# A change to a kernel

A Trainium2 kernel in Tile for eight cores. Each change is traced through the code before it is run; then its result is given, and at the end why.

## The inputs

From the reference program:

~~~python
D_MODEL = 2048
BATCH = 1
SEQ = 256
DEPTH = 2
MLA_HEADS = 8
MLA_NOPE = 128
MLA_ROPE = 64
MLA_V = 128
MLA_Q_LORA = 512
MLA_KV_LORA = 256
MLA_WIDTH = MLA_HEADS * MLA_V
ROPE_THETA = 10000.0
SSM_WIDTH = D_MODEL // 4
SSM_GROUP = 16
SSM_GROUPS = SSM_WIDTH // SSM_GROUP
SSM_STATE = 64
DIL_WIDTH = D_MODEL // 4
DIL_HEAD_DIM = 64
DIL_HEADS = DIL_WIDTH // DIL_HEAD_DIM
DIL_PATTERNS = ((128, 1), (512, 4), (2048, 16))
BLOCK = 128
MIX_WIDTH = MLA_WIDTH + SSM_WIDTH + DIL_WIDTH
IN_SPLITS = (MLA_Q_LORA, MLA_KV_LORA, MLA_ROPE, SSM_WIDTH, DIL_WIDTH, DIL_WIDTH, DIL_WIDTH)
IN_WIDTH = sum(IN_SPLITS)
D_FF = ((8 * D_MODEL + 3 * 256 - 1) // (3 * 256)) * 256
NORM_EPS = 1e-6
kernel_name = "hymba_mla_s5_dilated_hybrid"
~~~

The reference program's inputs, by name, type and shape, before any split over the cores:

~~~text
x: bfloat16 [1, 256, 2048]
g_mix: bfloat16 [2, 2048]
w_in: bfloat16 [2, 2048, 2880]
g_q: bfloat16 [2, 512]
w_uq: bfloat16 [2, 512, 1536]
g_kv: bfloat16 [2, 256]
w_ukv: bfloat16 [2, 256, 2048]
a_re: bfloat16 [2, 32, 64]
a_im: bfloat16 [2, 32, 64]
b_re: bfloat16 [2, 32, 64, 16]
b_im: bfloat16 [2, 32, 64, 16]
c_re: bfloat16 [2, 32, 16, 64]
c_im: bfloat16 [2, 32, 16, 64]
d_skip: bfloat16 [2, 32, 16]
log_dt: bfloat16 [2, 32]
w_glu: bfloat16 [2, 512, 1024]
b_glu: bfloat16 [2, 1024]
g_out_mla: bfloat16 [2, 1024]
g_out_ssm: bfloat16 [2, 512]
g_out_dil: bfloat16 [2, 512]
w_o: bfloat16 [2, 2048, 2048]
g_ffn: bfloat16 [2, 2048]
w_gate: bfloat16 [2, 2048, 5632]
w_up: bfloat16 [2, 2048, 5632]
w_down: bfloat16 [2, 5632, 2048]
g_final: bfloat16 [2048]
~~~

## The kernel

This version passes the check below. Parts that the changes do not touch are left out, as marked.

~~~python
import math
import ml_dtypes
import numpy as np
import concourse.bass as bass
from concourse import mybir
A8 = ("core_a", "core_b", "hbm")
G = [list(range(8))]
BF = mybir.dt.bfloat16
HF = mybir.dt.float16
F32 = mybir.dt.float32
Alu = mybir.AluOpType
Act = mybir.ActivationFunctionType
AX = mybir.AxisListType
S = 256
NEG = -1.0e30
MAGIC = 12582912.0
EPS = 1e-6
def input_shard_spec():
    return {
        "w_uq": (None, None, A8),
        "w_ukv": (None, None, A8),
        "a_re": (None, A8, None),
# ... lines 23 to 40 left out
    cols, off = [], {}
    def put(name, arr):
        a = np.zeros((128, arr.shape[1]), np.float64)
        a[: arr.shape[0]] = arr
        off[name] = (sum(c.shape[1] for c in cols), arr.shape[1])
        cols.append(a)
# ... lines 47 to 79 left out
def kernel(tc, ins, outs):
    nc = tc.nc
    V, A, PE, GP, SY = nc.vector, nc.scalar, nc.tensor, nc.gpsimd, nc.sync
# ... lines 83 to 103 left out
    DVE_ET = mybir.EngineType.DVE
    with ExitStack() as es:
# ... lines 106 to 111 left out
        def ps(shape, dt=F32, name="pst"):
            n = int(np.prod(shape[1:]))
            full = pp.tile([128, 512 if dt == F32 else 1024], dt, name=name, tag="ps")
            v = full[0 : shape[0], 0:n]
            if len(shape) == 3:
                v = v.rearrange("p (a b) -> p a b", a=shape[1])
            return v
        TAGB = {"f1": 5, "rst": 3, "b5": 14, "row": 2, "rowb": 4, "acct": 2}
        def t(shape, dt=BF, name="wt", bufs=1, pool=None, tag=None):
            return (pool or ap).tile(shape, dt, name=name, tag=tag or name, bufs=TAGB.get(tag, bufs))
        def f1(name):
            return t([128, 256], F32, name, tag="f1")
        def b5(name, p=128, dt=HF):
            return t([p, 256], dt, name, tag="b5")
        def bc(v, n):
            return v.unsqueeze(1).to_broadcast([v.shape[0], n, v.shape[1]])
        ld = GP.dma_start
        xt = [t([128, 2048], BF, f"xt{i}", tag=f"T{i}") for i in range(2)]
        for i in range(2):
# ... lines 131 to 139 left out
        A.dma_start(out=T0[:], in_=ins["g_mix"][0, :].rearrange("(k p) -> k p", p=128))
        TA = t([36, 128], BF, "TA", pool=cp)
        LD = t([36, 2], BF, "LD", pool=cp)
        V.memset(TA[:], 0.0)
        A.dma_start(out=LD[32:36, :], in_=ins["log_dt"].rearrange("l (j g) -> (l j) g", j=2))
        GP.dma_start(out=TA[0:4, :], in_=ins["a_im"].rearrange("l (j g) n -> (l j) (g n)", j=2))
        GP.dma_start(out=TA[4:8, :], in_=ins["a_re"].rearrange("l (j g) n -> (l j) (g n)", j=2))
        blob = t([128, blob_np.shape[1]], BF, "blob", pool=cp)
        blobm = t([128, 264], BF, "blobm", pool=cp)
        blobh = t([128, blobh_np.shape[1]], HF, "blobh", pool=cp)
        inflight, gates = [], []
        def wload(out, in_, depth=3):
            d = SY.dma_start(out=out, in_=in_)
            while gates:
                tc.add_manual_dep(
                    d.ins, gates.pop().ins.name,
                    mybir.DependencyInfo(mybir.DependencyClass.Sync, mybir.DependencyReason.DATA), reason="gate",
                )
            if len(inflight) >= depth:
                tc.add_manual_dep(
                    d.ins, inflight[-depth].ins.name,
                    mybir.DependencyInfo(mybir.DependencyClass.Sync, mybir.DependencyReason.DATA), reason="pace",
                )
            inflight.append(d)
        def load_win(l):
            def src(base, n):
                return ins["w_in"][l, :, bass.ds(pid_s * n + base, n)].rearrange("(k p) c -> p k c", p=128)
            wA = t([128, 16, 104], BF, "wA", pool=wp)
            wB = t([128, 16, 128], BF, "wB", pool=wp)
            wC = t([128, 16, 128], BF, "wC", pool=wp)
            dep = 3 if l else 5
            wload(wB[:, :, 0:64], src(832, 64), 9)
            wload(wB[:, :, 64:128], src(1344, 64), 9)
            if l == 0:
                wload(blobm[:], blobm_d[:, :], dep)
            a_ = src(0, 104)
            for h in range(2):
                wload(wA[:, 8 * h : 8 * h + 8, :], a_[:, 8 * h : 8 * h + 8, :], dep)
            wload(wC[:, :, 64:128], src(1856, 64), dep)
            wload(wC[:, :, 0:64], src(2368, 64), dep)
            if l == 0:
                wload(blob[:], blob_d[:, :], dep)
                wload(blobh[:], blobh_d[:, :], dep)
            return wA, wB, wC
        win = [load_win(0), None]
        T1 = t([16, 128], BF, "T1", pool=cp)
        V.memset(T1[:], 0.0)
        tio = t([128, 256], F32, "tio", pool=cp)
        GP.iota(tio[:], [[1, 256]], base=0, channel_multiplier=0, allow_small_or_imprecise_dtypes=True)
        bt = t([128, 2, 2, 2, 16], BF, "bt", pool=cp)
        def ld_b(l):
            for i, nm in enumerate(("b_re", "b_im")):
                ld(out=bt[:, l, i], in_=ins[nm][l].rearrange("(j g) n p -> (g n) j p", j=2))
# ... lines 193 to 205 left out
        ld(out=oht[:], in_=oh_d[:, bass.ds(pid_g, 1)])
        smask = t([104, 4], BF, "smask", pool=cp)
        ld(out=smask[:], in_=smask_d[bass.ds(pid_g, 1), :, :].rearrange("o p c -> (o p) c"))
        selt = t([32, 132], BF, "selt", pool=cp)
        ld(out=selt[:], in_=sel_d[:, :])
        hlm = t([4, 1], F32, "hlm", pool=cp)
        ld(out=hlm[:], in_=hlm_d[:, :])
# ... lines 213 to 217 left out
        V.memset(halfpi[:], math.pi / 2)
        magic = t([128, 1], F32, "magic", pool=cp)
        V.memset(magic[:], MAGIC)
        def table(name):
            A.preload_act_table_set(name)
        LNEXP, EXPTANH, SILU = "natural_log_exp_and_others", "exp_and_others", "silu_and_others"
        def warm(n):
            p = ps([128, 256])
            for _ in range(n):
                PE.matmul(p, ones[:, 0:128], ones[:], start=True, stop=True)
        wq_t = t([104, 5, 256], BF, "wqs", pool=wp)
        wk_t = t([104, 4, 256], BF, "wks", pool=wp)
        GP.memset(wq_t[:, 4, :], 0.0)
        GP.memset(wk_t[:, 0, :], 0.0)
        GP.memset(wk_t[:, 3, :], 0.0)
        def gate(ins_):
            inflight.clear()
            gates.append(ins_)
        def load_attn(l):
            wq, wk = wq_t, wk_t
            dep = 8
            uq = ins["w_uq"]
            for d0, s0, n in ((0, 0, 192), (192, 160, 32), (224, 128, 32)):
                wload(wq[:, 0:4, d0 : d0 + n], uq[l, 0:416, s0 : s0 + n].rearrange("(s p) c -> p s c", p=104), dep)
                wload(wq[0:96, 4, d0 : d0 + n], uq[l, 416:512, s0 : s0 + n], dep)
            wload(wk[96:104, 0, :], ins["w_ukv"][l, 0:8, :], dep)
            wload(wk[:, 1:3, :], ins["w_ukv"][l, 8:216, :].rearrange("(s p) c -> p s c", p=104), dep)
            wload(wk[0:40, 3, :], ins["w_ukv"][l, 216:256, :], dep)
            return {"q": wq, "kv": wk}
        def load_glu(l, w):
            wg = t([128, 4, 128], BF, "wglu", pool=wp)
            for h in range(2):
                wload(
                    wg[:, :, h * 64 : (h + 1) * 64],
                    ins["w_glu"][l, :, bass.ds(pid_s * 64 + 512 * h, 64)].rearrange("(q a) c -> q a c", a=4), 8,
                )
            w["glu"] = wg
        def load_wo(l, w, between=()):
            between = list(between)
            def small(n=2):
                for _ in range(min(n, len(between))):
                    between.pop(0)()
            wo = t([128, 8, 256], BF, "wo", pool=wp)
            wod = t([128, 4, 256], BF, "wod", pool=wp)
            wos = t([128, 4, 256], BF, "wos", pool=wp)
            wload(wod[:], ins["w_o"][l, 1536:2048, :].rearrange("(q a) c -> q a c", a=4), 3 if l else 6)
            small()
            for h in range(2):
                small()
                wload(
                    wo[:, 4 * h : 4 * h + 4, :],
                    ins["w_o"][l, 512 * h : 512 * h + 512, :].rearrange("(k p) c -> p k c", p=128), 3 if l else 6,
                )
            wload(wos[:], ins["w_o"][l, 1024:1536, :].rearrange("(q a) c -> q a c", a=4), 3 if l else 6)
            small(9)
            w["o"], w["od"], w["os"] = wo, wod, wos
        def alloc_a():
            return [t([128, 16, 256], BF, nm + "0", pool=wp) for nm in ("w_gate", "w_up")]
        def load_a(l, ws, p0, p1, depth=3):
            for p_ in range(p0, p1):
                g, k = p_ // 4, p_ % 4 * 4
                wload(
                    ws[g][:, k : k + 4, :],
                    ins[("w_gate", "w_up")[g]][l, k * 128 : (k + 4) * 128, 0:256].rearrange("(k p) c -> p k c", p=128), depth,
                )
        def alloc_b():
            return [t([128, 16, 448], BF, nm + "1", pool=wp) for nm in ("w_gate", "w_up")]
        def load_b(l, ws, k0, k1, depth):
            for k in range(k0, k1, 2):
                for nm, w in zip(("w_gate", "w_up"), ws):
                    wload(
                        w[:, k : k + 2, :],
                        ins[nm][l, k * 128 : (k + 2) * 128, 256:704].rearrange("(k p) c -> p k c", p=128), depth,
                    )
# ... lines 292 to 311 left out
        B = [t([128, 8, 256], BF, f"B{i}", pool=rp) for i in range(10)]
# ... lines 313 to 317 left out
        def sq_v(i, lo, hi, c):
            x_ = xt[i][:, lo:hi]
            V.scalar_tensor_tensor(junk2[:, lo:hi], x_, 1.0, x_, Alu.mult, Alu.mult, accum_out=ss0[:, i, c : c + 1])
        def sq_a(i, lo, hi, c):
            A.activation(out=junk[:, lo:hi], in_=xt[i][:, lo:hi], func=Act.Square, accum_out=ss0[:, i, c : c + 1])
        z4 = lambda n, pool=cp: t([128, 4], F32, n, pool=pool)
        edt, are, rd, r4, th, f0r, f0, f0a, s1, c1 = [
            z4("q_" + n) for n in ("edt", "are", "rd", "r", "th", "f0r", "f0", "f0a", "s1", "c1")
        ]
# ... lines 327 to 333 left out
        GM = t([128, 16], F32, "GM", pool=cp)
        GA = t([128, 36], F32, "GA", pool=cp)
# ... lines 336 to 345 left out
        A.activation(out=edt[:], in_=GA[:, 32:36], func=Act.Exp)
# ... lines 347 to 349 left out
        A.activation(out=rs0[:], in_=ssum[:], func=Act.Ln, scale=1.0 / 2048, bias=eps[:])
        A.activation(out=rs0[:], in_=rs0[:], func=Act.Exp, scale=-0.5)
# ... lines 352 to 359 left out
        V.tensor_sub(f0[:], th[:], f0r[:])
        V.scalar_tensor_tensor(f0a[:], f0[:], -1.0, f0[:], Alu.mult, Alu.max)
        A.activation(out=r4[:], in_=rd[:], func=Act.Exp)
        TWOPI = 2 * math.pi * (1 - 1e-7)
        SINT = "trig_and_small"
        table(SINT)
        A.activation(out=s1[:], in_=f0[:], func=Act.Sin, scale=TWOPI)
        A.activation(out=c1[:], in_=f0a[:], func=Act.Sin, scale=-TWOPI, bias=halfpi[:])
        hT0 = lambda k: B[8 + k // 8][:, k % 8, :].bitcast(HF)
        for kq in range(8):
            tp = ps([128, 2, 256])
            for kk in range(2):
                k = kq * 2 + kk
                for i in range(2):
                    PE.matmul(
                        tp[:, kk, i * 128 : (i + 1) * 128], xt[i][:, k * 128 : (k + 1) * 128], D0[:, i, :],
                        start=True, stop=True,
                    )
            k = kq * 2
            if kq in (2, 4, 6):
                for kk in range(2):
                    A.activation(out=hT0(k + kk), in_=tp[:, kk, :], func=Act.Copy, scale=GM[:, k + kk : k + kk + 1])
            else:
                V.tensor_tensor(
                    B[8 + k // 8][:, k % 8 : k % 8 + 2, :].bitcast(HF), tp,
                    GM[:, k : k + 2].unsqueeze(2).to_broadcast([128, 2, 256]), Alu.mult,
                )
            if kq == 0:
# ... lines 388 to 392 left out
        V.tensor_copy(identht[:], ident)
        identh = identht[:]
        def tables(l):
            rr = t([128, 2, 256], F32, f"s_rr{l}", pool=cp)
            cs = t([128, 2, 256], HF, f"s_cos{l}", pool=cp)
            sn = t([128, 2, 256], HF, f"s_sin{l}", pool=cp)
            angs = []
            for j in range(2):
                J = slice(2 * l + j, 2 * l + j + 1)
                fr, rn = f1("s_fr"), f1("s_rn")
                A.activation(out=fr[:], in_=tio[:], func=Act.Copy, scale=f0[:, J])
                A.activation(out=rn[:], in_=fr[:], func=Act.Identity, bias=magic[:])
                V.scalar_tensor_tensor(fr[:], rn[:], -MAGIC, fr[:], Alu.add, Alu.subtract)
                angs.append((fr, rn))
            for j in range(2):
                fr, rn = angs[j]
                A.activation(out=rn[:], in_=fr[:], func=Act.Abs)
                A.activation(out=cs[:, j, :], in_=rn[:], func=Act.Sin, scale=-TWOPI, bias=halfpi[:])
                A.activation(out=sn[:, j, :], in_=fr[:], func=Act.Sin, scale=-TWOPI)
                J = slice(2 * l + j, 2 * l + j + 1)
                (V if l else GP).tensor_scalar(rr[:, j, :], tio[:], 0.0, r4[:, J], Alu.mult, Alu.add)
            (V if l else GP).memset(rr[:, :, 0:1], 0.0)
            return dict(rr=rr, cs=cs, sn=sn)
        cre, cim = z4("q_cre"), z4("q_cim")
        def zoh():
            nr, ni, t1, t2 = [t([128, 4], F32, f"s_z{i}") for i in range(4)]
            V.tensor_mul(nr[:], r4[:], c1[:])
            V.tensor_mul(ni[:], r4[:], s1[:])
            V.tensor_scalar_add(nr[:], nr[:], -1.0)
            V.tensor_mul(t1[:], nr[:], are[:])
            V.tensor_mul(t2[:], ni[:], GA[:, 0:4])
            V.tensor_add(cre[:], t1[:], t2[:])
            V.tensor_mul(cre[:], cre[:], den[:])
            V.tensor_mul(t1[:], ni[:], are[:])
            V.tensor_mul(t2[:], nr[:], GA[:, 0:4])
            V.tensor_sub(cim[:], t1[:], t2[:])
            V.tensor_mul(cim[:], cim[:], den[:])
        def mats_b(l):
            J = slice(2 * l, 2 * l + 2)
            wide = lambda c: c[:, J].unsqueeze(1).unsqueeze(3).to_broadcast([128, 2, 2, 16])
            pq = t([128, 2, 2, 2, 16], F32, "s_pq")
            bb = t([128, 2, 2, 16], F32, "s_bb")
            V.tensor_tensor(pq[:, 0], bt[:, l], wide(cre), Alu.mult)
            V.tensor_tensor(pq[:, 1], bt[:, l], wide(cim), Alu.mult)
            V.tensor_sub(bb[:, 0], pq[:, 0, 0], pq[:, 1, 1])
            V.tensor_add(bb[:, 1], pq[:, 1, 0], pq[:, 0, 1])
            bx = t([128, 2, 8, 16], HF, "s_bx")
            bm = cst("bmask")
            for i in range(2):
                V.tensor_tensor(
                    bx[:, i].rearrange("p (j a) c -> p j a c", j=2),
                    bb[:, i].unsqueeze(2).to_broadcast([128, 2, 4, 16]),
                    bm.rearrange("p (j a) -> p j a", j=2).unsqueeze(3).to_broadcast([128, 2, 4, 16]),
                    Alu.mult,
                )
            return bx
        def mats_bt(l, d, bx):
            bp = ps([64, 4, 128], HF)
            for i in range(2):
                for j in range(2):
                    PE.transpose(
                        bp[:, 2 * i + j, :], bx[:, i, 4 * j : 4 * j + 4, :].rearrange("p a b -> p (a b)"), identh
                    )
            BT = t([64, 4, 128], HF, f"s_BT{l}", pool=cp)
            V.tensor_copy(BT[:], bp)
            d["BT"] = BT
        def mats_c(l):
            cx = t([64, 2, 256], BF, "s_cx")
            for i in range(2):
                V.tensor_tensor(
                    cx[:, i, :].rearrange("p (a b) -> p a b", a=4),
                    bc(ct[:, l, i, :], 4),
                    cst("cmask", 64).rearrange("p (a b) -> p a b", a=4),
                    Alu.mult,
                )
            return cx
        def mats_ct(l, d, cx):
            cps = ps([128, 4, 64], BF)
            for i in range(2):
                for j in range(2):
                    PE.transpose(cps[:, 2 * i + j, :], cx[:, i, j * 128 : (j + 1) * 128], ident[0:64, 0:64])
            CT = t([128, 3, 2, 64], BF, f"s_CT{l}", pool=cp)
            for v, (i, sg) in enumerate(((0, 1.0), (0, -1.0), (1, -1.0))):
                V.tensor_scalar_mul(CT[:, v], cps[:, 2 * i : 2 * i + 2, :], sg)
            d["CT"] = CT
        def cst(name, p=128):
            b_, of = (blobh, offh) if name in offh else (blobm, offm) if name in offm else (blob, off)
            o, n = of[name]
            return b_[0:p, o : o + n]
        zoh()
        ssm = [tables(0), None]
        GP.dma_start(out=T1[8:10, 0:64], in_=ins["g_out_ssm"][:, :])
        GP.dma_start(out=T1[12:14, 0:64], in_=ins["g_out_dil"][:, :])
        GP.dma_start(out=T1[10:12, :], in_=ins["g_out_mla"][:, :])
        GP.dma_start(out=T1[14:16, 0:64], in_=ins["d_skip"].rearrange("l g p -> l (g p)"))
        gfin = t([128, 256], BF, "gfin", pool=cp)
        gc_own = t([104, 2], F32, "gc_own", pool=cp)
        R = {
            "cg": B[0][0:104].bitcast(HF), "yse": B[6][:, 0:4].bitcast(HF), "sg": B[7][:, 0:4].bitcast(HF), "dg": B[2][:, 0:4].bitcast(HF),
            "mg": B[3][:].bitcast(HF), "xg0": B[4][:], "xg1": B[5][:],
            "hg0": B[0][:], "hg1": B[1][:], "hg2": B[2][:], "hg3": B[3][:], "hg4": B[6][:], "hgh": B[7][:, 0:4],
            "nx0": B[8][:].bitcast(HF), "nx1": B[9][:].bitcast(HF), "fg0": B[4][:], "fg1": B[5][:],
        }
        for nm, shp, dt_ in (
            ("cst", [32, 256], BF), ("dst", [8, 512], BF), ("mst", [8, 256], BF),
            ("xst", [8, 256], BF), ("nst", [8, 256], BF), ("fs0", [128, 8, 1], F32), ("fs1", [128, 8, 1], F32),
        ):
            R[nm] = t(shp, dt_, "r_" + nm, pool=rp)[:]
        SETS = [
            ["cg", "cst", "yse", "dg", "mg", "dst", "mst", "sg", "xg0", "xg1", "xst"],
            ["hg0", "hg1", "hg2", "hg3", "hg4", "hgh"],
            ["nx0", "nx1", "nst"],
            ["fs0", "fg0", "fs1", "fg1"],
        ]
        def rstd_bc(st, selcol, K, name, lnv=None):
            p = ps([128, 256])
            PE.matmul(p, ones[0:8, 0:128], st[0:8, :], start=True, stop=True)
            lnv = f1("lnv") if lnv is None else lnv
            A.activation(out=lnv[:], in_=p, func=Act.Ln, scale=1.0 / 2048, bias=eps[:])
            o = t([128, 256], F32, name, tag="rst")
            A.activation(out=o[:], in_=lnv[:], func=Act.Exp, scale=-0.5)
            return o
        identf = t([128, 128], F32, "identf", pool=cp)
        GT = t([128, 16], F32, "GT", pool=cp)
# ... lines 517 to 519 left out
        st_ = []
        st_.append(lambda: SY.dma_start(out=T1[2:6, :], in_=ins["g_ffn"].rearrange("l (k p) -> (l k) p", p=128)))
        st_.append(lambda: SY.dma_start(out=T1[0:2, :], in_=ins["g_mix"][1, bass.ds(pid_s * 256, 256)].rearrange("(k p) -> k p", p=128)))
        for h in range(2):
            st_.append(lambda h=h: SY.dma_start(out=T1[6:8, h * 64 : (h + 1) * 64], in_=ins["b_glu"][:, bass.ds(pid_s * 64 + 512 * h, 64)]))
        wat = load_attn(0)
        load_glu(0, wat)
# ... lines 527 to 536 left out
        for l in range(2):
            if True:
                state = {}
                def open_set(i):
                    if "es" in state:
                        state.pop("es").close()
                    if i is None:
                        return
                    st = state["es"] = ExitStack()
                    names = SETS[i]
                    cc = st.enter_context(
                        tc.collective(replica_groups=G, shared_outs=[R[n] for n in names], sems=len(names))
                    )
                    state["cc"], state["sem"] = cc, dict(zip(names, cc.sems))
                def bcast(nm, src, pat="R p f -> S p R f"):
                    kw = {}
                    if nm in ("yse", "sg", "dg", "hgh"):
                        pat, kw = "R (p a) f -> S (R p) a f", {"sizes": {"a": 4}}
                    cc, sem, dst = state["cc"], state["sem"], R[nm]
                    inc = cc.remote_dma_broadcast_einops(dst, src, remote_sem=sem[nm], repeat=pat, **kw)
                    cc.wait_inc(sem[nm], inc, acquire=[dst])
                open_set(0)
                def sumrow(nm, srcs, rows=128, eng=None):
                    p = ps([1, 256])
                    for i, s_ in enumerate(srcs):
                        PE.matmul(p, ones[0:rows, 0:1], s_, start=(i == 0), stop=(i == len(srcs) - 1))
                    row = t([1, 256], BF, "row_" + nm, tag="rowb")
                    if eng is None:
                        A.activation(out=row[:], in_=p, func=Act.Copy)
                    else:
                        eng.tensor_copy(row[:], p)
                    bcast(nm, row[:], "R p f -> S (R p) f")
                hk = (lambda k: R["nx%d" % (k % 2)][:, k // 2, :]) if l else hT0
                korder = [2 * r for r in range(8)] + [2 * r + 1 for r in range(8)]
                if l == 0:
                    korder = list(range(16))
                wA, wB, wC = win[l]
                def proj(w, M):
                    p = ps([M, 256])
                    for i, k in enumerate(korder):
                        PE.matmul(p, w[:, k, :], hk(k), start=(i == 0), stop=(i == 15))
                    return p
                def evac(p, M, name):
                    o = b5(name, M)
                    if l == 0:
                        V.tensor_copy(o[:], p)
                    else:
                        V.tensor_mul(o[:], p, rsx[0:M, :])
                    return o
                def proj_part(p, w, lo, hi):
                    r = []
                    for i in range(lo, hi):
                        k = korder[i]
                        r.append(PE.matmul(p, w[:, k, :], hk(k), start=(i == 0), stop=(i == 15)))
                    return r[0]
                sd = ssm[l]
                pC = ps([128, 256])
                if l == 0:
                    pB, cp_ = ps([128, 256]), ps([104, 256])
                    proj_part(pB, wB, 0, 8)
                else:
                    gate(proj_part(pC, wC, 0, 8))
                    wat = load_attn(1)
                    load_glu(1, wat)
# ... lines 601 to 603 left out
                if l == 1:
                    p = ps([128, 256])
                    PE.matmul(p, ones[0:8, 0:128], R["nst"][0:8, :], start=True, stop=True)
                    lnx = f1("lnx")
                    A.activation(out=lnx[:], in_=p, func=Act.Ln, scale=1.0 / 2048, bias=eps[:])
                    V.tensor_sub(lnx[:], lnx[:], lnrf[:])
                    rsx = t([128, 256], F32, "rsx", tag="rst")
                    A.activation(out=rsx[:], in_=lnx[:], func=Act.Exp, scale=-0.5)
                    rsx2 = t([4, 256], F32, "rsx2", tag="row")
                    A.activation(out=rsx2[:], in_=lnx[0:4, :], func=Act.Exp, scale=-1.0)
                proj_part(pB, wB, 8, 16)
                tB = evac(pB, 128, "tB")
                if l == 0:
                    bx0 = mats_b(0)
                    proj_part(cp_, wA, 0, 8)
                proj_part(cp_, wA, 8, 16)
                if l == 0:
                    gcp = ps([104, 2])
                    for l_ in range(2):
                        PE.matmul(gcp[:, l_ : l_ + 1], Tg[:, l_, :], oht[:], start=True, stop=True)
                    V.tensor_copy(gc_own[:], gcp)
                cm = b5("cm", 104)
                sqc = b5("sqc", 104, BF)
                def latent():
                    if l == 0:
                        V.tensor_scalar_mul(cm[:], cp_, gc_own[:, 0:1])
                    else:
                        V.scalar_tensor_tensor(cm[:], cp_, gc_own[:, 1:2], rsx[0:104, :], Alu.mult, Alu.mult)
                    bcast("cg", cm[:])
                latent()
                if l == 0:
                    A.activation(out=sqc[:], in_=cp_, func=Act.Square)
                rowp = ps([4, 256])
                chi = t([4, 256], BF, "chi", tag="rowb")
                if l == 0:
                    mats_bt(0, sd, bx0)
                    mats_ct(0, sd, mats_c(0))
                    PE.matmul(rowp, smask[:], sqc[:], start=True, stop=True)
                    A.activation(out=chi[:], in_=rowp, func=Act.Copy)
                    proj_part(pC, wC, 0, 8)
                buv = t([128, 4, 512], HF, "buv", tag="T1")
                bu = buv[:, 0:2, :]
                for i in range(2):
                    p = ps([128, 2, 256])
                    for j in range(2):
                        PE.matmul(p[:, j, :], sd["BT"][:, 2 * i + j, :], tB[0:64, :], start=True, stop=True)
                    pf = p.rearrange("p a b -> p (a b)")
                    if l and i:
                        V.tensor_copy(bu[:, i, :], pf)
                    else:
                        A.activation(out=bu[:, i, :], in_=pf, func=Act.Copy)
                if l:
                    A.activation(out=sqc[:], in_=cp_, func=Act.Square)
                    proj_part(pC, wC, 8, 12)
                    PE.matmul(rowp, smask[:], sqc[:], start=True, stop=True)
                    proj_part(pC, wC, 12, 16)
                else:
                    proj_part(pC, wC, 8, 16)
                csf = sd["cs"][:].rearrange("p a b -> p (a b)")
                snf = sd["sn"][:].rearrange("p a b -> p (a b)")
                rrf = sd["rr"][:].rearrange("p a b -> p (a b)")
                pa = t([128, 4, 512], HF, "pa", tag="T0")
                vv = buv[:, 2:4, :]
                gg = t([128, 2, 512], HF, "gg", tag="T2")
                pb = t([128, 4, 512], HF, "pb", tag="T0")
                if l:
                    V.tensor_mul(pa[:, 0, :], bu[:, 0, :], csf)
                if l == 1:
                    pr_ = t([4, 256], F32, "prow", tag="row")
                    V.tensor_mul(pr_[:], rowp, rsx2[:])
                    rowp = pr_[:]
                    A.activation(out=chi[:], in_=rowp, func=Act.Copy)
                else:
                    table(LNEXP)
                    crow = t([4, 256], BF, "crow", tag="rowb")
                    V.scalar_tensor_tensor(crow[:], chi[:], hlm[:], rowp, Alu.mult, Alu.add)
                    bcast("cst", crow[:], "R p f -> S (R p) f")
                if l == 0:
                    V.tensor_mul(pa[:, 0, :], bu[:, 0, :], csf)
                V.tensor_mul(pa[:, 1, :], bu[:, 1, :], snf)
                V.tensor_add(vv[:, 0, :], pa[:, 0, :], pa[:, 1, :])
                if l:
                    crow = t([4, 256], BF, "crow", tag="rowb")
                    V.scalar_tensor_tensor(crow[:], chi[:], hlm[:], rowp, Alu.mult, Alu.add)
                    bcast("cst", crow[:], "R p f -> S (R p) f")
                V.tensor_mul(pa[:, 3, :], bu[:, 0, :], snf)
                V.tensor_mul(pa[:, 2, :], bu[:, 1, :], csf)
                V.tensor_sub(vv[:, 1, :], pa[:, 2, :], pa[:, 3, :])
                cg = R["cg"]
                wq, wk = wat["q"], wat["kv"]
                qn, qp, kn, kr = [b5(n) for n in ("qn", "qp", "kn", "kr")]
                warm(8 if l else 2)
                ka_p = ps([128, 2, 256])
                PE.matmul(ka_p[:, 0, :], cst("e1", 104), cg[:, 7, :], start=True, stop=True)
                PE.matmul(ka_p[:, 1, :], cst("e2", 104), cg[:, 7, :], start=True, stop=True)
                kaE = t([128, 2, 256], HF, "kaE")
                A.activation(out=kaE[:], in_=ka_p, func=Act.Copy)
                k1, k2 = b5("k1"), b5("k2")
                GP.tensor_mul(k1[:], kaE[:, 0, :], cst("cosk"))
                GP.tensor_mul(k2[:], kaE[:, 1, :], cst("sink"))
                GP.tensor_add(kr[:], k1[:], k2[:])
                qk_p = ps([128, 2, 256])
                qp_p, qn_p = qk_p[:, 0, :], qk_p[:, 1, :]
                kn_p = ps([128, 256])
                for i in range(5):
                    PE.matmul(qp_p, wq[:, i, 128:256], cg[:, i, :], start=(i == 0), stop=(i == 4))
                qpE = b5("qpE")
                A.activation(out=qpE[:], in_=qp_p, func=Act.Copy)
                GP.tensor_mul(qp[:], qpE[:], cst("trigq"))
                for i in range(5):
                    PE.matmul(qn_p, wq[:, i, 0:128], cg[:, i, :], start=(i == 0), stop=(i == 4))
                A.activation(out=qn[:], in_=qn_p, func=Act.Copy)
                for i in range(4):
                    PE.matmul(kn_p, wk[:, i, 0:128], cg[:, 4 + i, :], start=(i == 0), stop=(i == 3))
                V.tensor_tensor_scan(gg[:, 0, :], rrf, vv[:, 0, :], 0.0, Alu.mult, Alu.add)
                tC = evac(pC, 128, "tC")
                V.tensor_tensor_scan(gg[:, 1, :], rrf, vv[:, 1, :], 0.0, Alu.mult, Alu.add)
                rkr = ps([128, 260])
                rc_p = rkr[:, 256:260].rearrange("p (a b) -> p a b", a=2)
                PE.matmul(rkr[:, 0:256], selt[:, 0:128], R["cst"], start=True, stop=True)
                for i in range(2):
                    PE.matmul(rc_p[:, i, :], R["cst"][:, i * 128 : (i + 1) * 128], selt[:, 128:130], start=True, stop=True)
                lnk = t([128, 260], F32, "lnk")
                A.activation(out=lnk[:], in_=rkr, func=Act.Ln, bias=eps[:])
                rkv = t([128, 260], F32, "rkv")
                A.activation(out=rkv[:], in_=lnk[:], func=Act.Exp, scale=-0.5)
                rc = rkv[:, 256:260].rearrange("p (a b) -> p a b", a=2)
                table(EXPTANH)
                V.tensor_mul(pb[:, 0, :], gg[:, 0, :], csf)
                V.tensor_mul(kn[:], kn_p, rkv[:, 0:256])
                rqs = t([128, 2], F32, "rqs")
                V.tensor_scalar_mul(rqs[:], rc[:, :, 0], 192 ** -0.5)
                V.tensor_mul(pb[:, 2, :], gg[:, 0, :], snf)
                V.tensor_mul(pb[:, 1, :], gg[:, 1, :], snf)
                V.tensor_mul(pb[:, 3, :], gg[:, 1, :], csf)
                dp = ps([128, 2, 64], HF)
                for i in range(2):
                    PE.transpose(dp[:, i, :], tC[0:64, i * 128 : (i + 1) * 128], identh[0:64, 0:64])
                vd = t([128, 2, 64], HF, "vd")
                A.activation(out=vd[:], in_=dp, func=Act.Copy)
                dmh, dml = cst("dmh"), cst("dml")
                sp_d = []
                for i in range(2):
                    N, mo = 128 * (i + 1), 128 * i
                    s_ = ps([128, N])
                    PE.matmul(s_, ident, dmh[:, mo : mo + N], start=True, stop=False)
                    PE.matmul(s_, ident, dml[:, mo : mo + N], start=False, stop=False)
                    PE.matmul(s_, tB[64:128, i * 128 : (i + 1) * 128], tC[64:128, 0:N], start=False, stop=True)
                    sp_d.append((s_, N))
                def softmax_max(sp, scale, name):
                    nms = []
                    for i, (s_, N) in enumerate(sp):
                        nm = t([128, 1], F32, name + "_m", bufs=2)
                        V.reduce_max(nm[:], s_, AX.X)
                        if isinstance(scale, float):
                            V.tensor_scalar_mul(nm[:], nm[:], -scale)
                        else:
                            V.tensor_scalar(nm[:], nm[:], scale[i], -1.0, Alu.mult, Alu.mult)
                        nms.append(nm)
                    return nms
                def softmax_exp(sp, nms, scale, name):
                    prs = []
                    for i, (s_, N) in enumerate(sp):
                        pr = b5(name + "_p")
                        sm_ = t([128, 1], F32, name + "_s", bufs=2)
                        sc = scale if isinstance(scale, float) else scale[i]
                        A.activation(out=pr[:, 0:N], in_=s_, func=Act.Exp, scale=sc, bias=nms[i][:], accum_out=sm_[:])
                        prs.append((pr, N, sm_))
                    return prs
                def softmax_div(prs):
                    for pr, N, sm_ in prs:
                        V.reciprocal(sm_[:], sm_[:])
                        V.tensor_scalar_mul(pr[:, 0:N], pr[:, 0:N], sm_[:])
                def transposed(prs, name):
                    pt = ps([128, 3, 128], HF)
                    for i, (pr, N, _) in enumerate(prs):
                        for kb in range(N // 128):
                            PE.transpose(pt[:, i + kb, :], pr[:, kb * 128 : (kb + 1) * 128], identh)
                    o = t([128, 3, 128], HF, name + "_pT")
                    V.tensor_copy(o[:], pt)
                    return o
                def pv(o_ps, v0, v1, pT):
                    PE.matmul(o_ps[:, 0:128], v0, pT[:, 0, :], start=True, stop=True)
                    PE.matmul(o_ps[:, 128:256], v0, pT[:, 1, :], start=True, stop=False)
                    PE.matmul(o_ps[:, 128:256], v1, pT[:, 2, :], start=False, stop=True)
                sp_m = []
                mm = cst("mmask")
                for i in range(2):
                    N = 128 * (i + 1)
# ... lines 793 to 890 left out
                def rstd_f(p, n, name):
                    lnv = f1("lnv")
                    A.activation(out=lnv[:], in_=p, func=Act.Ln, scale=1.0 / n, bias=eps[:])
                    o = t([128, 256], F32, name, tag="rst")
                    A.activation(out=o[:], in_=lnv[:], func=Act.Exp, scale=-0.5)
                    return o
                def rstd_y(st, n, name):
                    p = ps([128, 256])
                    PE.matmul(p, ones[0:8, 0:128], st[0:8, :], start=True, stop=True)
                    return rstd_f(p, n, name)
                acc = t([128, 2, 256], F32, "acc", tag="acct")
                last = []
                def wo_half(p, w_, src, m):
                    n = w_.shape[1]
                    for k in range(n):
                        mm_ = PE.matmul(
                            p[:, m, :], w_[:, k, m * 128 : (m + 1) * 128], src[:, k, :], start=(k == 0), stop=(k == n - 1)
                        )
                        last.append(mm_)
                def wo_acc(p, rs, prev):
                    tmp = t([128, 2, 256], F32, "tm2")
                    V.tensor_tensor(tmp[:], p, bc(rs, 2), Alu.mult)
                    V.tensor_add(acc[:], prev, tmp[:])
# ... lines 914 to 968 left out
                def rfget():
                    return rstd_bc(R["xst"], 2, 8, "rf", lnrf)
                warm(1)
                pw = [ps([128, 256]) for _ in range(4)]
                def wsl(g, k, i):
                    c = 0 if i < 2 else 1
                    return wcols[c][g][:, k, (i - 2 * c) * 128 : (i - 2 * c) * 128 + 128]
# ... lines 976 to 993 left out
                for i in range(5):
                    if i < 2:
                        pg, pu = pw[2 * i], pw[2 * i + 1]
                    else:
                        pg, pu = ps([128, 256]), ps([128, 256])
                        if i == 2:
                            for k in range(16):
                                for lst, p_ in ((0, pg), (1, pu)):
                                    PE.matmul(p_, wsl(lst, k, i), hx(k), start=(k == 0), stop=(k == 15))
                        else:
                            for lst, p_ in ((0, pg), (1, pu)):
                                for k in range(16):
# ... lines 1006 to 1011 left out
                    V.tensor_mul(u_[:], pu, rf[:])
                    held.append((f"hg{i}", s_, u_))
                    if i >= 2:
                        for nm_, a_, b_ in held:
                            h_ = b5("f_h", dt=BF)
                            V.tensor_mul(h_[:], a_[:], b_[:])
                            bcast(nm_, h_[:])
                        held = []
# ... lines 1020 to 1026 left out
                th_ = f1("f_th")
                V.tensor_mul(th_[:], ph, rf[:])
                sh = b5("f_sh")
                A.activation(out=sh[64:128, :], in_=th_[0:64, :], func=Act.Silu)
                hh = b5("f_hh", dt=BF)
                V.tensor_mul(hh[64:128, :], sh[64:128, :], th_[64:128, :])
                bcast("hgh", hh[64:128, :])
                if l == 0:
                    bx = mats_b(1)
                    cx = mats_c(1)
                    table(SINT)
                    ssm[1] = tables(1)
                table(LNEXP)
                open_set(2 + l)
                pieces = [(wd[i][:], R[f"hg{i}"]) for i in range(5)] + [(wd["h"][:], R["hgh"])]
                if l == 0:
                    xn_ = t([128, 2, 256], F32, "xo", bufs=2)
                    xsh = xs[:].bitcast(HF)
                    for m in range(2):
                        pdn = ps([128, 256])
                        for pi, (w_, h_) in enumerate(pieces):
                            for r in range(w_.shape[1]):
                                PE.matmul(
                                    pdn, w_[:, r, m * 128 : (m + 1) * 128], h_[:, r, :],
                                    start=(pi == 0 and r == 0), stop=(pi == 5 and r == 3),
                                )
                        V.tensor_add(xn_[:, m, :], xm[:, m, :], pdn)
                        V.scalar_tensor_tensor(
                            xsh[:, m, :], xn_[:, m, :], GT[:, m : m + 1], rf[:], Alu.mult, Alu.mult
                        )
                        bcast(f"nx{m}", xsh[:, m, :])
                        if m == 0:
                            mats_bt(1, ssm[1], bx)
                            mats_ct(1, ssm[1], cx)
                        A.activation(out=sqx[:, m, :], in_=xn_[:, m, :], func=Act.Square)
                    pB = ps([128, 256])
                    for r in range(8):
                        PE.matmul(pB, win[1][1][:, 2 * r, :], R["nx0"][:, r, :], start=(r == 0), stop=False)
                    cp_ = ps([104, 256])
                    for r in range(8):
                        PE.matmul(cp_, win[1][0][:, 2 * r, :], R["nx0"][:, r, :], start=(r == 0), stop=False)
                    sumrow("nst", [sqx[:, 0, :], sqx[:, 1, :]])
                    xo = xn_
                    wd = {}
                else:
                    xmT = t([128, 2, 256], F32, "xmT", tag="acct")
                    for i in range(2):
# ... lines 1074 to 1077 left out
                    for i in range(2):
                        p = ps([128, 256])
                        for pi, (w_, h_) in enumerate(pieces):
                            for r in range(w_.shape[1]):
                                PE.matmul(
                                    p, h_[:, r, i * 128 : (i + 1) * 128], w_[:, r, :],
                                    start=(pi == 0 and r == 0), stop=(pi == 5 and r == 3),
                                )
                        xf = f1("xf")
# ... lines 1087 to 1104 left out
~~~

## The check

Each version is built for the chip and then run in the instruction-level simulator with its race detector on. The run must end, and the outputs must be finite and agree with the reference within bounds. A version can fail by a data race, a semaphore race, a deadlock, NaN or inf, wrong values, a read of memory that it has not written, or a refusal by the build. The simulator fills memory that was never written with NaN and refuses most reads of bytes that still belong to an earlier tile. Tile gives a tile its slot at its first write; tiles of one tag take their slots in the order in which the code first writes them, while other ready work may be reordered; a deadlock over slots is found when the kernel is built.

## Change 1, to the kernel above

~~~diff
--- before.py
+++ after.py
@@ -168,15 +168,20 @@
             wB = t([128, 16, 128], BF, "wB", pool=wp)
             wC = t([128, 16, 128], BF, "wC", pool=wp)
             dep = 3 if l else 5
-            wload(wB[:, :, 0:64], src(832, 64), 9)
-            wload(wB[:, :, 64:128], src(1344, 64), 9)
+            def cols(w, d0, base, n):
+                a_ = src(base, n)
+                for h in range(2 if l else 1):
+                    k0, k1 = (8 * h, 8 * h + 8) if l else (0, 16)
+                    wload(w[:, k0:k1, d0 : d0 + n], a_[:, k0:k1, :], dep)
+            cols(wB, 0, 832, 64)
+            cols(wB, 64, 1344, 64)
             if l == 0:
                 wload(blobm[:], blobm_d[:, :], dep)
             a_ = src(0, 104)
             for h in range(2):
                 wload(wA[:, 8 * h : 8 * h + 8, :], a_[:, 8 * h : 8 * h + 8, :], dep)
-            wload(wC[:, :, 64:128], src(1856, 64), dep)
-            wload(wC[:, :, 0:64], src(2368, 64), dep)
+            cols(wC, 64, 1856, 64)
+            cols(wC, 0, 2368, 64)
             if l == 0:
                 wload(blob[:], blob_d[:, :], dep)
                 wload(blobh[:], blobh_d[:, :], dep)
@@ -227,9 +232,9 @@
                 PE.matmul(p, ones[:, 0:128], ones[:], start=True, stop=True)
         wq_t = t([104, 5, 256], BF, "wqs", pool=wp)
         wk_t = t([104, 4, 256], BF, "wks", pool=wp)
-        GP.memset(wq_t[:, 4, :], 0.0)
-        GP.memset(wk_t[:, 0, :], 0.0)
-        GP.memset(wk_t[:, 3, :], 0.0)
+        V.memset(wq_t[:, 4, :], 0.0)
+        V.memset(wk_t[:, 0, :], 0.0)
+        V.memset(wk_t[:, 3, :], 0.0)
         def gate(ins_):
             inflight.clear()
             gates.append(ins_)
@@ -402,7 +407,9 @@
                 fr, rn = f1("s_fr"), f1("s_rn")
                 A.activation(out=fr[:], in_=tio[:], func=Act.Copy, scale=f0[:, J])
                 A.activation(out=rn[:], in_=fr[:], func=Act.Identity, bias=magic[:])
-                V.scalar_tensor_tensor(fr[:], rn[:], -MAGIC, fr[:], Alu.add, Alu.subtract)
+                (V if l else GP).scalar_tensor_tensor(
+                    fr[:], rn[:], -MAGIC, fr[:], Alu.add, Alu.subtract
+                )
                 angs.append((fr, rn))
             for j in range(2):
                 fr, rn = angs[j]
@@ -459,7 +466,7 @@
         def mats_c(l):
             cx = t([64, 2, 256], BF, "s_cx")
             for i in range(2):
-                V.tensor_tensor(
+                (V if l else GP).tensor_tensor(
                     cx[:, i, :].rearrange("p (a b) -> p a b", a=4),
                     bc(ct[:, l, i, :], 4),
                     cst("cmask", 64).rearrange("p (a b) -> p a b", a=4),
@@ -473,7 +480,7 @@
                     PE.transpose(cps[:, 2 * i + j, :], cx[:, i, j * 128 : (j + 1) * 128], ident[0:64, 0:64])
             CT = t([128, 3, 2, 64], BF, f"s_CT{l}", pool=cp)
             for v, (i, sg) in enumerate(((0, 1.0), (0, -1.0), (1, -1.0))):
-                V.tensor_scalar_mul(CT[:, v], cps[:, 2 * i : 2 * i + 2, :], sg)
+                A.activation(out=CT[:, v], in_=cps[:, 2 * i : 2 * i + 2, :], func=Act.Copy, scale=sg)
             d["CT"] = CT
         def cst(name, p=128):
             b_, of = (blobh, offh) if name in offh else (blobm, offm) if name in offm else (blob, off)
@@ -481,6 +488,8 @@
             return b_[0:p, o : o + n]
         zoh()
         ssm = [tables(0), None]
+        bx0 = mats_b(0)
+        cx0 = mats_c(0)
         GP.dma_start(out=T1[8:10, 0:64], in_=ins["g_out_ssm"][:, :])
         GP.dma_start(out=T1[12:14, 0:64], in_=ins["g_out_dil"][:, :])
         GP.dma_start(out=T1[10:12, :], in_=ins["g_out_mla"][:, :])
@@ -614,13 +623,13 @@
                 proj_part(pB, wB, 8, 16)
                 tB = evac(pB, 128, "tB")
                 if l == 0:
-                    bx0 = mats_b(0)
                     proj_part(cp_, wA, 0, 8)
                 proj_part(cp_, wA, 8, 16)
                 if l == 0:
                     gcp = ps([104, 2])
                     for l_ in range(2):
                         PE.matmul(gcp[:, l_ : l_ + 1], Tg[:, l_, :], oht[:], start=True, stop=True)
+                    mats_bt(0, sd, bx0)
                     V.tensor_copy(gc_own[:], gcp)
                 cm = b5("cm", 104)
                 sqc = b5("sqc", 104, BF)
@@ -631,16 +640,8 @@
                         V.scalar_tensor_tensor(cm[:], cp_, gc_own[:, 1:2], rsx[0:104, :], Alu.mult, Alu.mult)
                     bcast("cg", cm[:])
                 latent()
-                if l == 0:
-                    A.activation(out=sqc[:], in_=cp_, func=Act.Square)
                 rowp = ps([4, 256])
                 chi = t([4, 256], BF, "chi", tag="rowb")
-                if l == 0:
-                    mats_bt(0, sd, bx0)
-                    mats_ct(0, sd, mats_c(0))
-                    PE.matmul(rowp, smask[:], sqc[:], start=True, stop=True)
-                    A.activation(out=chi[:], in_=rowp, func=Act.Copy)
-                    proj_part(pC, wC, 0, 8)
                 buv = t([128, 4, 512], HF, "buv", tag="T1")
                 bu = buv[:, 0:2, :]
                 for i in range(2):
@@ -648,17 +649,20 @@
                     for j in range(2):
                         PE.matmul(p[:, j, :], sd["BT"][:, 2 * i + j, :], tB[0:64, :], start=True, stop=True)
                     pf = p.rearrange("p a b -> p (a b)")
-                    if l and i:
+                    if i:
                         V.tensor_copy(bu[:, i, :], pf)
                     else:
                         A.activation(out=bu[:, i, :], in_=pf, func=Act.Copy)
-                if l:
-                    A.activation(out=sqc[:], in_=cp_, func=Act.Square)
+                A.activation(out=sqc[:], in_=cp_, func=Act.Square)
+                if l == 0:
+                    mats_ct(0, sd, cx0)
+                    PE.matmul(rowp, smask[:], sqc[:], start=True, stop=True)
+                    A.activation(out=chi[:], in_=rowp, func=Act.Copy)
+                    proj_part(pC, wC, 0, 16)
+                else:
                     proj_part(pC, wC, 8, 12)
                     PE.matmul(rowp, smask[:], sqc[:], start=True, stop=True)
                     proj_part(pC, wC, 12, 16)
-                else:
-                    proj_part(pC, wC, 8, 16)
                 csf = sd["cs"][:].rearrange("p a b -> p (a b)")
                 snf = sd["sn"][:].rearrange("p a b -> p (a b)")
                 rrf = sd["rr"][:].rearrange("p a b -> p (a b)")
@@ -666,8 +670,7 @@
                 vv = buv[:, 2:4, :]
                 gg = t([128, 2, 512], HF, "gg", tag="T2")
                 pb = t([128, 4, 512], HF, "pb", tag="T0")
-                if l:
-                    V.tensor_mul(pa[:, 0, :], bu[:, 0, :], csf)
+                V.tensor_mul(pa[:, 0, :], bu[:, 0, :], csf)
                 if l == 1:
                     pr_ = t([4, 256], F32, "prow", tag="row")
                     V.tensor_mul(pr_[:], rowp, rsx2[:])
@@ -678,8 +681,6 @@
                     crow = t([4, 256], BF, "crow", tag="rowb")
                     V.scalar_tensor_tensor(crow[:], chi[:], hlm[:], rowp, Alu.mult, Alu.add)
                     bcast("cst", crow[:], "R p f -> S (R p) f")
-                if l == 0:
-                    V.tensor_mul(pa[:, 0, :], bu[:, 0, :], csf)
                 V.tensor_mul(pa[:, 1, :], bu[:, 1, :], snf)
                 V.tensor_add(vv[:, 0, :], pa[:, 0, :], pa[:, 1, :])
                 if l:
@@ -702,8 +703,7 @@
                 GP.tensor_mul(k1[:], kaE[:, 0, :], cst("cosk"))
                 GP.tensor_mul(k2[:], kaE[:, 1, :], cst("sink"))
                 GP.tensor_add(kr[:], k1[:], k2[:])
-                qk_p = ps([128, 2, 256])
-                qp_p, qn_p = qk_p[:, 0, :], qk_p[:, 1, :]
+                qp_p, qn_p = ps([128, 256]), ps([128, 256])
                 kn_p = ps([128, 256])
                 for i in range(5):
                     PE.matmul(qp_p, wq[:, i, 128:256], cg[:, i, :], start=(i == 0), stop=(i == 4))
@@ -713,16 +713,16 @@
                 for i in range(5):
                     PE.matmul(qn_p, wq[:, i, 0:128], cg[:, i, :], start=(i == 0), stop=(i == 4))
                 A.activation(out=qn[:], in_=qn_p, func=Act.Copy)
+                rkr = ps([128, 260])
+                rc_p = rkr[:, 256:260].rearrange("p (a b) -> p a b", a=2)
+                PE.matmul(rkr[:, 0:256], selt[:, 0:128], R["cst"], start=True, stop=True)
+                for i in range(2):
+                    PE.matmul(rc_p[:, i, :], R["cst"][:, i * 128 : (i + 1) * 128], selt[:, 128:130], start=True, stop=True)
                 for i in range(4):
                     PE.matmul(kn_p, wk[:, i, 0:128], cg[:, 4 + i, :], start=(i == 0), stop=(i == 3))
                 V.tensor_tensor_scan(gg[:, 0, :], rrf, vv[:, 0, :], 0.0, Alu.mult, Alu.add)
                 tC = evac(pC, 128, "tC")
                 V.tensor_tensor_scan(gg[:, 1, :], rrf, vv[:, 1, :], 0.0, Alu.mult, Alu.add)
-                rkr = ps([128, 260])
-                rc_p = rkr[:, 256:260].rearrange("p (a b) -> p a b", a=2)
-                PE.matmul(rkr[:, 0:256], selt[:, 0:128], R["cst"], start=True, stop=True)
-                for i in range(2):
-                    PE.matmul(rc_p[:, i, :], R["cst"][:, i * 128 : (i + 1) * 128], selt[:, 128:130], start=True, stop=True)
                 lnk = t([128, 260], F32, "lnk")
                 A.activation(out=lnk[:], in_=rkr, func=Act.Ln, bias=eps[:])
                 rkv = t([128, 260], F32, "rkv")
~~~

### Trace

1. The hunks in order.
 - (a) `load_win`: a local helper `cols` loads wB and wC, one DMA per half when l=1, depth `dep` in place of 9 for wB.
 - (b) Three memsets of `wq_t`/`wk_t` move from GP to V.
 - (c) `tables`: `scalar_tensor_tensor` on `fr` moves to GP for l=0.
 - (d) `mats_c`: `tensor_tensor` into `cx` moves to GP for l=0.
 - (e) `mats_ct`: three scaled copies PSUM to SBUF move from V to A.
 - (f) `bx0`, `cx0` are made right after `tables(0)`.
 - (g) `mats_bt(0)` moves between the `gcp` matmuls and the copy of `gc_own`.
 - (h) For l=0, `sqc`, `mats_ct`, `rowp`, `chi` and all of pC move behind the `bu` loop; `bu[:,1]` goes to V in both layers.
 - (i) The `pa[:,0]` product comes before `crow` for l=0.
 - (j) `qk_p` becomes two tiles of tag "ps".
 - (k) The `rkr` matmuls move before the `kn_p` matmuls.

2. Hunk (a). For l=0 the inner loop has one trip with k0,k1 = 0,16, so `cols(wB, 0, 832, 64)` writes `wB[:, 0:16, 0:64]`, the same bytes as before; the second call writes columns 64:128. For l=1 the trips are 0:8 and 8:16, source and destination both [128,8,64]. All 16 k and all 128 columns are written in wB and wC. Can pacing index badly? `if len(inflight) >= depth` guards `inflight[-depth]`, with depth 5 or 3. Each edge points from a newer DMA to an older one, so pacing cannot close a cycle. The name `cols` is local to `load_win` and calls only `src` and `wload`, both in scope.

3. Hunk (b). V writes SBUF in BF. The later `wload(wq[0:96, 4, ...])` overwrites partitions 0 to 95 of slice 4; partitions 96 to 103 keep zero. The same holds for `wk[96:104, 0]` and `wk[0:40, 3]`. The DMA is traced after the memset on the same tile, so Tile draws the write-after-write edge whichever engine wrote. The memsets have no input to wait for, so they cannot hold V up.

4. Hunk (c). Operands are `fr`, `rn`, both F32 SBUF [128,256], with immediate -MAGIC; no PSUM is involved, so the GpSimd ban on PSUM is not met. Is the op itself legal on GpSimd? The kernel already uses GP for `tensor_scalar`, `tensor_mul`, `tensor_add`; the Trainium skill does not say that `scalar_tensor_tensor` is absent there, nor that it is present, so a residual risk stays. Values: rn is the rounded number plus 12582912; adding -MAGIC gives an exact integer in fp32, then the subtraction of `fr` follows. fp32 on either engine gives the same result. In place `fr` to `fr` is element for element, each core on its own partitions. Producer and consumer are both A (`Identity` before, `Abs` after), so the waits are cross-engine and Tile emits them. Tag "f1" has 5 slots; the two trips take 4 tiles, and in the second loop both are still live, so no fifth or sixth is requested inside `tables`.

5. Hunks (d) and (f). `cx` is [64,2,256] BF in SBUF; `ct` and `cst("cmask", 64)` are SBUF, so the operands' memory is legal for GP. Does anything exist too late? `cst` is defined just above `zoh()`, and the calls come after it. `cre`, `cim` are written by `zoh()` on V, before `mats_b(0)` on V; same-engine order with true dependencies is traced by Tile. `blob`, `blobm`, `blobh` are loaded in `load_win(0)`, long before. `bt` is filled by `ld_b`, whose call and the loads of `ct` lie in left-out lines; where these stand is not shown, so nothing is concluded against them.

6. Lifetimes from (f). `s_bx`, `s_cx`, `s_pq`, `s_bb` have one slot each. The next writers are `mats_b(1)` and `mats_c(1)`, at the end of layer 0. Last readers of the first `s_bx` and `s_cx` tiles are `mats_bt(0, sd, bx0)` and `mats_ct(0, sd, cx0)`, both earlier in layer 0; the first `s_pq` and `s_bb` tiles are last read inside `mats_b(0)` itself. The slots come free. No size changes.

 Could GP block? `cx0` on GP waits for the mask's blob DMA, which is on SY, whose edges were shown to point back only. The T1 loads behind it in the code on GP at most start later; no printed SY blob load waits on them.

7. Hunk (e). `cps` is PSUM BF [128,4,64]; A reads any dtype there. The slice `cps[:, 2*i:2*i+2, :]` is [128,2,64], matching `CT[:, v]`, with i = 0, 0, 1 and scales 1, -1, -1. `Copy` with a numeric scale is already used from PSUM in `hT0`. `Copy` is filler in every table set by the Trainium skill's ScalarE page, so the change of active set does not matter.

8. Hunk (g). PE: two `gcp` matmuls, then four transposes into `bp`; V: `BT` copy, then `gc_own` copy. `bx0` came from V much earlier. `identh` is ready before `tables`. `gcp` and `bp` are separate tiles, hence separate banks by the tag's padding to a full bank. `sd["BT"]` is set before the `bu` loop reads it; in layer 1 `mats_bt(1, ssm[1], bx)` still sets it. `latent()` reads `gc_own` afterwards.

9. Hunk (h). For l=0 pC now has one call 0 to 16: `start=(i == 0)`, `stop=(i == 15)`, one group. For l=1 `proj_part(pC, wC, 0, 8)` stands in the earlier branch, followed by 8:12 and 12:16; complete as well. Is `sqc` read before written? A writes it, then `PE.matmul(rowp, smask[:], sqc[:])`; both layers have it in that order. `rowp` is written before `chi` in layer 0 and before `pr_` in layer 1. `hT0` lives in B[8], B[9]; these are targets only of "nx0"/"nx1", in a set opened at the end of layer 0, after pC is finished.

10. PSUM slots, first writes for l=0 from pB: pB, cp_, gcp, bp, bu0, bu1, cps, rowp, pC, warm, ka, qp, qn, rkr, kn, dp. The count of slots stands in left-out lines; at most eight banks exist. Suppose eight in rotation: pC needs pB, freed by tB; warm needs cp_, freed by `cm` and `sqc`; ka needs gcp, qp needs bp, qn needs bu0, rkr needs bu1, kn needs cps (freed by CT on A, which precedes the A copies of qp and qn), dp needs rowp (freed by `chi` and `crow`). The next tile, the first `s_`, needs pC, freed by `tC` on V, whose scans need only `vv` and `rrf`. Every releaser stands earlier in code than the tile needing it. Unevacuated at `kn_p`: at most pC, qp, qn, rkr, kn, with ka already draining on A. No slot cycle is seen.

11. Hunk (i) and `bu`. `bu[:,0]` from A, `bu[:,1]` from V; `pa[:,0]` on V waits for A's copy, which waits only for PE. `crow` follows and needs A's `chi` and `rowp`. A does not wait on `pa`. `pb` in tag T0 is first written after `pa`'s last read by `V.tensor_sub(vv[:,1])`, on V before the scans.

12. Hunk (j). `qp_p` and `qn_p` are each [128,256] F32 and no printed line names `qk_p` afterwards. Splitting also lets A read qp while PE writes qn in another bank.

13. Hunk (k). `rkr` needs `R["cst"]` from all cores. Each core's `crow` depends on `rowp`, `chi`, `hlm`, on `cp_`, and in layer 1 on "nst", none of which needs `kn_p` or `rkr`. So PE stalling there cannot prevent a peer's send. The wait in `bcast` precedes in code. The three groups in `rkr` are single matmuls on disjoint columns, so a later start clears bits but no data. `kn_p` has its own bank, and V's `kn` reads after `rkv`, as required.

14. Weighing. Nothing printed leads to a fault. The riskiest new accesses are the GP `scalar_tensor_tensor`, closed as to memory by its F32 SBUF operands but not as to op support, and the later pC in layer 0, closed by the order of releases in step 10. A build refusal of the GP op is the chief alternative. The forecast is that the version passes.

Verdict before the run: it passes the check (chance of passing: 77 in 100).

### Result

The version was refused by the build.

~~~text
ValueError: I-361: Engine Pool is invalid for TensorScalarPtr instruction. Must be DVE. A scalar_tensor_tensor runs only on the Vector engine (DVE), and the compiler refuses the program. Use nc.vector.scalar_tensor_tensor
~~~

## Trying a fix

The message says that a `scalar_tensor_tensor` was given to the Pool engine, while the instruction must be on DVE. The change has one such place: `(V if l else GP).scalar_tensor_tensor(` in `tables`. `ssm = [tables(0), None]` calls it with l equal to 0, so the choice falls on GP, for both trips of the loop over j. Step 4 left exactly this support open, and step 14 named a refusal as the chief alternative. A repair that keeps the operation has to issue it on V in both layers. Two Pool operations could replace it, but the line itself is the fault, and the form on V passed in the version before. The other printed `scalar_tensor_tensor` calls are already on V; `mats_c` gives GP a plain `tensor_tensor`, the kind behind `GP.tensor_mul`, so it stays.

~~~diff
--- before.py
+++ after.py
@@ -408,7 +408,5 @@
                 A.activation(out=fr[:], in_=tio[:], func=Act.Copy, scale=f0[:, J])
                 A.activation(out=rn[:], in_=fr[:], func=Act.Identity, bias=magic[:])
-                (V if l else GP).scalar_tensor_tensor(
-                    fr[:], rn[:], -MAGIC, fr[:], Alu.add, Alu.subtract
-                )
+                V.scalar_tensor_tensor(fr[:], rn[:], -MAGIC, fr[:], Alu.add, Alu.subtract)
                 angs.append((fr, rn))
             for j in range(2):
~~~

With the operation on V, no printed `scalar_tensor_tensor` goes to Pool, and the operands, tiles and slots stay as they were. The patch brings no new tile. The risk lies in what the refusal hid: the early `mats_b(0)` and `mats_c(0)`, whose loads stand partly in left-out lines, and the new order of the tag "ps" tiles in both layers. Step 10 found no slot cycle there, so a pass is more likely. Chance of passing: 82 in 100.

The patched version passed the check.

The run confirms that the refusal came from this one call: with it back on V the version builds and passes. It was not run on a chip. The patch cures the fault and orders nothing more than the code before the change did. It gives up one part of the change, the layer 0 move of this operation to GP; the other hunks stay, though no run tested any of them alone. No second printed place needs mending. The reasoning before the run leaned on step 10 for the tiles of tag "ps" in both layers, but step 10 counted only those of layer 0; for layer 1 only the passing run speaks.

## Why change 1 failed

The rule that decides the case is that `scalar_tensor_tensor` may be issued on the Vector engine alone. It comes from the build's message. Operands, dtypes, order and semaphores play no part. Before the change the line in `tables` read `V.scalar_tensor_tensor(fr[:], rn[:], -MAGIC, fr[:], Alu.add, Alu.subtract)` for both layers, which kept it legal.

On a chip. The build refuses this version, so no program exists and nothing reaches a chip.

The trace in hindsight. Step 4 went wrong. It asked "Is the op itself legal on GpSimd?" and left the question as "a residual risk". Step 14 named a build refusal of this op as the chief alternative but still forecast a pass, and its "Nothing printed leads to a fault" is false, since the printed call on GP is the fault. That `tensor_scalar`, `tensor_mul` and `tensor_add` run on GP was taken as mild support, though it is no evidence for another instruction. The printed code offered a hint, not proof: each printed `scalar_tensor_tensor` of the kernel before the change stands on V, although neighbouring work in `tables` was already on GP for layer 0.

Step 10's eight slots were a supposition, since the pool's count is not printed; the patched version keeps that order of tiles and passes. Step 7's "`Copy` with a numeric scale is already used from PSUM in `hT0`" is false: the scale there is `GM[:, k + kk : k + kk + 1]`, a per-partition operand, and no printed `Copy` of the kernel before the change has a numeric scale. This did not matter for the refusal, and the patched version keeps `scale=sg` in `mats_ct`.

To carry over. When a change moves an instruction to another engine, check that this very instruction is allowed there, apart from its operands and memory: `scalar_tensor_tensor` belongs on the Vector engine only, even where `tensor_scalar` and `tensor_tensor` build on GpSimd.
